# A change to a kernel

A Trainium2 kernel in Tile. Each change is traced through the code before it is run; then its result is given, and at the end why.

## The inputs

From the reference program:

~~~python
D_MODEL = 1024
BATCH = 1
SEQ = 512
DEPTH = 1
MIX_A = D_MODEL // 2
MIX_B = D_MODEL - MIX_A
CHUNK = 128
A_GROUPS = 4
A_GROUP_DIM = MIX_A // A_GROUPS
B_HEAD_DIM = 64
B_HEADS = MIX_B // B_HEAD_DIM
LORA_W = 64
LORA_A = 64
LORA_G = 160
RWKV_COLS = 3 * MIX_B + LORA_W + LORA_A + LORA_G
IN_COLS = 2 * MIX_A + RWKV_COLS
FFN_HIDDEN = ((8 * D_MODEL + 3 * 256 - 1) // (3 * 256)) * 256
ALPHA = (2 * DEPTH) ** 0.25
BETA = (8 * DEPTH) ** -0.25
LN_EPS = 1e-5
GN_EPS = 64e-5
D_MIX = D_MODEL
D_NSA = D_MIX // 2
D_CONV = D_MIX - D_NSA
HEAD_DIM = 64
N_HEADS = D_NSA // HEAD_DIM
N_KV = 2
REP = N_HEADS // N_KV
KV_W = N_KV * HEAD_DIM
N_GATES = 3 * N_HEADS
D_IN = D_NSA + 6 * KV_W + N_GATES + 3 * D_CONV
L_CMP = 32
S_CMP = 16
L_SLC = 64
N_SEL = 16
WINDOW = 512
Q_BLOCK = 128
CMP_HIDDEN = 256
CONV_W = 3
D_FF = 2816
N_BUCKETS = 32
MAX_DIST = 128
RMS_EPS = 1e-6
NEG = -1e30
FORCE_BONUS = 1e4
_drawn_inputs = setup_inputs
def setup_inputs(seed=0):
    out = dict(first_inputs(seed))
    for name, value in second_inputs(seed + 1).items():
        if name != "x":
            out[name + "_2"] = value
    return out
def setup_inputs(seed=0):
    import zlib
    import numpy as np
    out = dict(_drawn_inputs(seed))
    spreads = {}
    factors = {'b_ada': 2.867,
     'sg_ln_g': 8.0,
     'sg_ln_b': 38.459,
     'b_s': 4.264,
     'w_up': 7.739,
     'a0': 8.0,
     'k_k': 36.487,
     'k_a': 8.0,
     'lnx_g': 8.0,
     'lnx_b': 40.588,
     'pe_cmp_k_2': 3.769}
    for name, (base, spread) in spreads.items():
        noise = np.random.default_rng([zlib.crc32(name.encode()), seed]).standard_normal(out[name].shape)
        drawn = base * np.exp(spread * noise) if base else spread * noise
        out[name] = jnp.asarray(drawn.astype(out[name].dtype))
    for name, factor in factors.items():
        out[name] = (out[name] * factor).astype(out[name].dtype)
    return out
~~~

## The kernel

This version passes the check below. Parts that the changes do not touch are left out, as marked.

~~~python
import bisect
import heapq
import math
from contextlib import ExitStack, contextmanager
import numpy as np
import concourse.bass as bass
import concourse.tile as tile
from concourse import mybir
F32 = mybir.dt.float32
F32R = mybir.dt.float32r
I32 = mybir.dt.int32
AF = mybir.ActivationFunctionType
ALU = mybir.AluOpType
AX = mybir.AxisListType
PSUM = bass.MemoryType.PSUM
DRAM = bass.MemoryType.DRAM
S = 512
# ... lines 18 to 20 left out
LN_EPS = 1e-5
GN_EPS = 64e-5
RMS_EPS = 1e-6
NEG = -1e30
NFF = 22
HALVES = (slice(0, 256), slice(256, 512))
# ... lines 27 to 32 left out
VOFF = {}
_o = 0
for _n, _l in _VECS:
# ... lines 36 to 42 stand in the diff
    COFF[_n] = _o
    _o += _l
NCON = _o
def _units(w, splits):
    k, n = w.shape
    npad = -n % 128
    if npad:
        w = np.concatenate([w, np.zeros((k, npad), w.dtype)], 1)
    return np.ascontiguousarray(w.reshape(k // 128, 128, -1, 128).transpose(2, 1, 0, 3).reshape(-1, 128, k))
def _consts():
    f = np.float32
    i = np.arange(128)
    same = (i[:, None] // 64 == i[None] // 64).astype(f)
    c = {
        "ident": np.eye(128, dtype=f),
        "blk": same,
        "blkc": (np.eye(128) - same / 64).astype(f),
        "ones": np.full((128, 128), 1.0 / D, f),
        "tril": (i[:, None] <= i[None]).astype(f),
    }
# ... lines 63 to 68 stand in the diff
    y = np.arange(640)
    d = 511 - y
    dm = np.maximum(d, 1).astype(f)
    large = 16 + (np.log(dm / f(16)) / f(math.log(128 / 16)) * f(16)).astype(np.int32)
    b = np.where(d < 16, d, np.minimum(large, 31))
    hot = np.zeros((33, 640), f)
# ... lines 75 to 77 left out
    return np.ascontiguousarray(con), np.ascontiguousarray(scan), hot
def pack(inp):
    g = {k: np.asarray(v) for k, v in inp.items()}
    f = np.float32
    def col(v):
        v = v.reshape(-1)
        if v.size % 128:
            v = np.concatenate([v, np.zeros(-v.size % 128, v.dtype)])
# ... lines 86 to 90 left out
    yperm = np.concatenate([np.r_[64 * h:64 * h + 64, 64 * h + 128:64 * h + 192] for h in (0, 1, 4, 5)])
# ... lines 92 to 98 left out
    for n, l in _VECS:
# ... lines 100 to 105 left out
        assert cols[-1].shape == (128, l), (n, cols[-1].shape)
    a["vec"] = np.ascontiguousarray(np.concatenate(cols, 1))
# ... lines 108 to 137 left out
class Recorder:
# ... lines 139 to 160 left out
    def at(self, prio, ahead=15000.0):
        old, self.prio, self.ahead = (self.prio, self.ahead), prio, ahead
        yield
        self.prio, self.ahead = old
    @staticmethod
    def box(ap):
# ... lines 167 to 171 left out
        ps, pn = d[0]
# ... lines 173 to 175 left out
    def copy(self, out, in_):
        self.either(("vector", "tensor_copy", (out, in_), {}), ("scalar", "copy", (out, in_), {}))
    def either(self, *alts):
        self.add(*alts[0])
        op = self.ops[-1]
        for e, m, a, k in alts[1:]:
            op["alts"].append((e, m, a, k, self.cost(e, m, op)))
# ... lines 183 to 195 left out
        for aps, write in ((ins, False), (outs, True)):
# ... lines 197 to 203 left out
        for aps, write in ((ins, False), (outs, True)):
# ... lines 205 to 223 left out
    def cost(e, m, op):
# ... lines 225 to 242 left out
        ps = any(x.space == PSUM for x in op["ins"])
# ... lines 244 to 250 left out
        if m == "bn_stats":
            f = op["ins"][0].shape[-1]
        if m in ("tensor_scalar", "tensor_copy", "memset") and not ps and o.space != PSUM:
            return 60 + 0.53 * f + 60 * ptr
        return 65 + 1.05 * f + 60 * ptr
    def schedule(self):
        ops = self.ops
        N = len(ops)
        succ = [[] for _ in ops]
# ... lines 260 to 264 left out
        first, last = {}, {}
        for op in ops:
            for t in op["names"]:
                if t in self.tile_tag:
                    first.setdefault(t, op["n"])
                    last[t] = op["n"]
        tags = {k: [] for k in self.slots}
        for t in sorted(first, key=lambda t: (first[t], t)):
            tags[self.tile_tag[t]].append(t)
        pos, live = {}, {}
        for k, lst in tags.items():
            ends = []
            L = []
            for i, t in enumerate(lst):
                pos[t] = i
                ends = [e for e in ends if e >= first[t]] + [last[t]]
# ... lines 281 to 287 left out
        lacks = [0] * N
        uses = {}
        for op in ops:
# ... lines 291 to 296 stand in the diff
        behind = [0.0] * N
        start = [None] * N
        state = {"table": 0, "dma": 0.0, "ring": 0.0}
# ... lines 300 to 319 left out
        def regrant(k, now):
            again = True
            while again and pending[k] and free[k] > 0:
                again = False
                for item in sorted(pending[k]):
                    _, _, t, n = item
                    if t in granted:
                        pending[k].remove(item)
                        got(n, now)
                        again = True
                        break
                    if may(k, t):
                        pending[k].remove(item)
                        give(k, t)
                        got(n, now)
# ... lines 335 to 341 left out
                front[k] += 1
        def got(n, now):
            lacks[n] -= 1
# ... lines 345 to 350 stand in the diff
                push(max(now, ready_at[n]), "ready", n)
                return
            for t in need:
                pending[self.tile_tag[t]].append((ops[n]["pr"], n, t, n))
            for k in {self.tile_tag[t] for t in need}:
                push(max(now, ready_at[n]), "rel", (k, None))
# ... lines 357 to 361 left out
        while heap:
            t = heap[0][0]
            touched = set()
# ... lines 365 to 370 stand in the diff
                elif kind == "free":
                    idle[x] = True
                    touched.add(x)
                else:
                    k, tn = x
                    if tn is not None:
# ... lines 377 to 379 left out
            for e in self.ENGINES:
                if e not in touched or not idle[e]:
                    continue
                while avail[e] and start[avail[e][0][1]] is not None:
# ... lines 384 to 387 left out
                if e == "scalar":
                    best = None
                    for c in avail[e]:
                        if c[0] == pr and start[c[1]] is None:
                            s = self.table(ops[c[1]])
                            key = (0 if s in (0, state["table"]) else 1, c[1])
                            if best is None or key < best:
# ... lines 395 to 426 left out
                for y in succ[x]:
# ... lines 428 to 436 left out
                    ready_at[y] = max(ready_at[y], r)
# ... lines 438 to 445 left out
        if len(seqs) != N:
            stuck = [n for n in range(N) if start[n] is None]
# ... lines 448 to 450 left out
    def table(self, op):
        e, m, a, k, _ = op["alts"][0]
# ... lines 453 to 455 left out
    def issue(self, tc):
        seqs = self.schedule()
        with tc.manual_schedule():
            for x in seqs:
                op = self.ops[x]
                e, m, a, k, _ = op["call"]
                op["i"] = getattr(getattr(self.nc, e), m)(*a, **k)
class Net:
    NT = 72
    NW = 9
    def __init__(self, ctx, tc, a, o, tap=None):
        self.a, self.o = a, o
        self.nc = Recorder(tc.nc)
        self._tap = tap or (lambda *k: None)
        pool = lambda n, **k: ctx.enter_context(tc.tile_pool(name=n, bufs=1, **k))
# ... lines 471 to 476 stand in the diff
    def mm(self):
        self.n += 1
        return self.nc.tile(self.ps, [128, S], F32, "mm", f"mm{self.n}", 2)
    def aux(self, tag, shape=None):
        self.n += 1
        return self.nc.tile(self.ps, shape or [128, S], F32, tag, f"{tag}{self.n}", 1)
    def sm(self, shape, tag, bufs=2):
        self.n += 1
        return self.nc.tile(self.sp, shape, F32, tag, f"{tag}{self.n}", bufs)
    def const(self, shape, name):
        return self.cp.tile(shape, F32, name=name)
    def dram(self, shape, name):
        return self.dp.tile(shape, F32, name=name)
# ... lines 490 to 494 left out
    def C(self, name):
        return self.con[:, COFF[name]:COFF[name] + dict(_CONS)[name]]
    def tt(self, out, a, b, op):
        self.nc.either(("vector", "tensor_tensor", (out, a, b, op), {}), ("gpsimd", "tensor_tensor", (out, a, b, op), {}))
# ... lines 499 to 506 stand in the diff
        self.n += 1
        raw, h, l = (nc.tile(self.wp, [128, 8, 128], t, "w", f"w{self.n}{x}", self.NW) for x, t in zip("rhl", (F32, F32R, F32R)))
        with nc.at(-1):
            o = 0
            for ap in aps:
                n = ap.shape[1] // 128
                nc.sync.dma_start(raw[:, o:o + n], ap.rearrange("p (k c) -> p k c", k=n))
                o += n
            nc.scalar.copy(h[:, :o], raw[:, :o])
            self.tt(l[:, :o], raw[:, :o], h[:, :o].bitcast(F32), ALU.subtract)
        return h, l
    def passes(self, p, u, o, xs, ts, first, last):
        nc = self.nc
        h, l = u
        n = len(xs)
        for i, (w, s) in enumerate(((h, 0), (h, 1), (l, 0))):
            for k in range(n):
                nc.tensor.matmul(p, w[:, o + k], xs[k][s][:, ts], start=(first and i == 0 and k == 0),
# ... lines 525 to 527 left out
    def gemm(self, w, j, xs, k0=0, units=None, ts=slice(0, S)):
        p = self.mm()[:, 0:ts.stop - ts.start]
        nk = len(xs)
        for u, b in units or self.units(w, j, nk, k0):
            self.passes(p, u, 0, xs[b:b + 8], ts, b == 0, b + 8 >= nk)
        return p
    def gemm_halves(self, w, js, xs, epi):
        us = [self.units(w, j, len(xs)) for j in js]
        for ts in HALVES:
            for j, u in zip(js, us):
                epi(j, self.gemm(w, j, xs, units=u, ts=ts), ts)
    def gemm_tail(self, w, js, xs, epi):
# ... lines 540 to 547 stand in the diff
                    self.passes(ps[j][i], u, 0, xs[b:e], ts, b == 0, False)
        for j in js:
            us[j] = self.wload(w[j][:, 128 * cuts[2]:])
        for i, ts in enumerate(HALVES):
            for j in js:
                self.passes(ps[j][i], us[j], 0, xs[cuts[2]:], ts, False, True)
                epi(j, ps[j][i], ts)
# ... lines 555 to 561 left out
    def ada(self, c0, c1, prio=None):
        nc = self.nc
        w_ada = self.a["wada"]
        p = self.aux("tr")
        for k in range(8):
            w = [self.T(), self.T()]
            for t, c in zip(w, (c0, c1)):
                with nc.at(nc.prio if prio is None else prio, 2000.0):
# ... lines 570 to 575 left out
        p2 = self.aux("tr")
        for j in range(2):
            nc.tensor.transpose(p2[:, 128 * j:128 * j + 128], m[:, 128 * j:128 * j + 128], self.C("ident"))
        for b, c in enumerate((c0, c1)):
# ... lines 580 to 583 left out
    def start(self):
        nc, a = self.nc, self.a
        xt = [[self.T() for _ in range(2)] for _ in range(4)]
# ... lines 587 to 596 left out
        with nc.at(0):
            for t in range(4):
                st = self.sm([128, 2, 6], "st")
                for h in range(2):
                    nc.vector.bn_stats(st[:, h], xt[t][h])
                nc.vector.bn_aggr(mvs[:, t], st)
            nc.vector.tensor_scalar(rs[:, 0], mvs[:, :, 1], LN_EPS, None, ALU.add)
            self.rsqrt(rs[:, 0])
            nc.vector.scalar_tensor_tensor(rs[:, 1], mvs[:, :, 0], -1.0, rs[:, 0], ALU.mult, ALU.mult)
            for h in range(2):
                for t in range(4):
                    x, m, o = xt[t][h], rs[:, 0, t:t + 1], rs[:, 1, t:t + 1]
                    nc.either(("vector", "tensor_scalar", (x, x, m, o, ALU.mult, ALU.add), {}),
                              ("scalar", "activation", (x, x, AF.Identity), {"scale": m, "bias": o}))
        egb = self.const([128, 16], "egb")
        nc.vector.tensor_scalar(egb, self.V("emb_ln_g", 0, 16), ALPHA, None, ALU.mult)
        x0 = []
        for j in range(8):
            p = self.aux(("pz", "pg")[j % 2])
            for t in range(4):
                nc.tensor.transpose(p[:, 128 * t:128 * t + 128], xt[t][j // 4][:, 128 * (j % 4):128 * (j % 4) + 128], self.C("ident"))
            x = self.T()
            nc.scalar.activation(x, p, AF.Identity, scale=egb[:, j:j + 1], bias=egb[:, 8 + j:9 + j])
            self.tap("x0", j, x)
            x0.append(x)
        self.xd = self.dram([8, 128, S], "xd")
        sc1 = self.const([128, 8], "sc1")
        hs = []
        tiles = (20, 12, 8, 16)
        ps = [self.mm(), self.mm(), self.aux("py"), self.aux("pu")]
        for half in range(2):
            with nc.at(0):
                self.ada(512 * half, D + 512 * half, -2 + half)
            b = 4 * half
            with nc.at(-2):
                nc.vector.tensor_scalar(sc1[:, b:b + 4], self.mod[:, 8 + b:12 + b], 1.0, 1 / ALPHA, ALU.add, ALU.mult)
            with nc.at(-2):
                for j in range(b, b + 4):
                    h = self.T()
                    nc.vector.tensor_scalar(h, x0[j], sc1[:, j:j + 1], self.mod[:, j:j + 1], ALU.mult, ALU.add)
                    hs.append(self.split(h))
# ... lines 638 to 645 stand in the diff
        t = self.T()
        nc.scalar.activation(t, p, AF.Copy, scale=self.omu[:, j:j + 1])
        nc.vector.scalar_tensor_tensor(t[:, 1:], p[:, :511], self.V("mu", j), t[:, 1:], ALU.mult, ALU.add)
        return t
    def shifted(self, j, hs, sep=False):
# ... lines 651 to 654 left out
        self.nc.scalar.activation(t, p, AF.Copy, scale=self.omu[:, j:j + 1])
        self.nc.scalar.activation(u, p, AF.Copy, scale=self.V("mu", j))
        self.tt(t[:, 1:], t[:, 1:], u[:, :511], ALU.add)
        return t
    def mixing1(self, hs, ps):
# ... lines 660 to 668 left out
        ident, blk = self.C("ident"), self.C("blk")
        wc = self.const([128, 4, 16], "wc")
        H = lambda e: slice(64 * e, 64 * e + 64)
        c3 = lambda t: t.rearrange("p (c t) -> p c t", t=32)
        r8 = lambda t: t.rearrange("p (c u) -> p c u", u=64)
        wdad = self.shift(ps[0], 12)
# ... lines 675 to 677 left out
        for p in range(4):
            for src, lo, vn, out in ((th, 0, "w0", sw), (wdad, 64, "a0", sa)):
                z = self.aux(("aux", "pz", "tr")[len(sw + sa) % 3])
                nc.tensor.matmul(z, lora[lo:lo + 64, 128 * p:128 * p + 128], src[lo:lo + 64], start=True, stop=True)
                t = self.T()
                nc.scalar.activation(t, z, AF.Sigmoid, bias=self.V(vn, p))
# ... lines 684 to 688 left out
        now = lambda p, sep=False: [lambda t=t: self.shifted(t + p, hs, sep) for t in (4, 0, 8)]
# ... lines 690 to 702 left out
        with nc.at(0):
            R = self.solve(1, ntd[1])
            Y += self.chain(1, pairs, R, wc)
        with nc.at(2):
# ... lines 707 to 712 left out
            res = []
            for j in range(8):
                q = self.gemm(a["wout"], j, ya)
                r = self.T()
                nc.sync.dma_start(r, self.xd[j])
                nc.vector.scalar_tensor_tensor(r, q, self.mod[:, 16 + j:17 + j], r, ALU.mult, ALU.add)
                res.append(r)
        yb = []
        with nc.at(1):
            for p in range(4):
                yc = self.aux("pz")
                nc.tensor.matmul(yc, self.C("blkc"), Y[p], start=True, stop=True)
                sq = self.T()
                nc.scalar.activation(sq, yc, AF.Square)
                rs = self.norms(sq, "pu", 1.0 / 64, GN_EPS)
# ... lines 728 to 731 left out
                for src, op in ((bv, ALU.add), (gate, ALU.mult)):
                    t = self.T()
                    nc.sync.dma_start(t, src[p])
                    self.tt(y, y, t, op)
                self.tap("yb", p, y)
                yb.append(self.split(y))
        return ya, yb, res
    def rsqrt(self, v):
        nc = self.nc
# ... lines 741 to 753 stand in the diff
        p = self.aux(tag, [128, 8])
        for s in range(4):
            nc.tensor.matmul(p[:, 2 * s:2 * s + 2], sq[:, 128 * s:128 * s + 128], self.C("half"), start=True, stop=True)
        v = self.sm([128, 8], "nrm", 3)
        if scale is None:
            nc.vector.tensor_scalar(v, p, eps, None, ALU.max)
        else:
            nc.vector.tensor_scalar(v, p, scale, eps, ALU.mult, ALU.add)
        self.rsqrt(v)
        w = self.T()
        nc.copy(w.rearrange("p (n d) -> p n d", d=64), v[:, :, None].to_broadcast([128, 8, 64]))
        b = self.aux(tag)
        for s in range(4):
            c = slice(128 * s, 128 * s + 128)
            nc.tensor.matmul(b[:, c], w[:, c], self.C("ident"), start=True, stop=True)
# ... lines 769 to 774 stand in the diff
        p = 2 * q + b
        H = lambda e: slice(64 * e, 64 * e + 64)
# ... lines 777 to 780 left out
        W = self.sm([128, 16, 33], "w1", 2)
        Wi = self.T()
        nc.gpsimd.memset(W[:, :, 0:1], 1.0)
        nc.scalar.activation(W[:, :, 1:33], c3(cs), AF.Exp, scale=-KAPPA)
        nc.scalar.activation(Wi, cs, AF.Exp, scale=KAPPA)
# ... lines 786 to 788 left out
        sq = self.T()
        nc.scalar.activation(sq, k, AF.Square, scale=self.V("k_k", p))
        rn = self.norms(sq, "aux", None, 1e-24)
# ... lines 792 to 795 left out
        self.tt(kb, kk, sa[p], ALU.mult)
        k2 = self.T()
        nc.vector.tensor_scalar(k2, sa[p], self.V("k_a", p), oka[:, p:p + 1], ALU.mult, ALU.add)
        self.tt(k2, k2, k, ALU.mult)
        self.tap("k2", p, k2)
        P, B = [], []
        for h in range(2):
            cc = slice(8 * h, 8 * h + 8)
# ... lines 804 to 806 left out
            self.tt(B[h][:, :, b], c3(kb)[:, cc], c3(Wi)[:, cc], ALU.mult)
            self.tt(B[h][:, :, 1 - b], c3(k2)[:, cc], c3(Wi)[:, cc], ALU.mult)
        r = rf()
        self.tap("r", p, r)
        for h in range(2):
            cc = slice(8 * h, 8 * h + 8)
            self.tt(P[h][:, :, 1], c3(r)[:, cc], W[:, cc, 1:33], ALU.mult)
        half = self.C("half")
        AR, BD, G, bt = [], [], [], []
        for i in range(4):
# ... lines 817 to 825 left out
            pg = self.aux("pg")
# ... lines 827 to 829 left out
            nc.vector.tensor_tensor(gt, pg.rearrange("p (c x) -> p c x", c=4), self.C("gmask")[:, None, :].to_broadcast([128, 4, 128]), ALU.mult)
# ... lines 831 to 858 left out
        nc.tensor.matmul(sb, self.C("blk"), bq, start=True, stop=True)
# ... lines 860 to 895 left out
    def chain(self, q, pairs, R, wc):
# ... lines 897 to 899 left out
        for c in range(16):
            i, ci, h, ch = c // 4, c % 4, c // 8, c % 8
            pz = self.aux("pz", [128, 64])
# ... lines 903 to 913 left out
            pu = self.aux("pu", [128, 64])
# ... lines 915 to 931 left out
            if ch == 0:
                py = self.aux("py", [128, 2, 8, 32])
# ... lines 934 to 962 left out
    def gmlp_v(self, hs):
        nc, a = self.nc, self.a
        ident = self.C("ident")
# ... lines 966 to 977 left out
        for n in range(4):
# ... lines 979 to 981 left out
            st, mv, rs = self.sm([128, 6], "st"), self.sm([128, 2], "mv"), self.sm([128, 1], "rs")
# ... lines 983 to 1002 left out
    def gmlp(self, vnd, ud):
# ... lines 1004 to 1007 left out
        nc.gpsimd.tensor_tensor(ws4, ws4, self.C("tril")[:, None, :].to_broadcast([128, 4, 128]), ALU.mult)
        bs = self.T()
        nc.sync.dma_start(bs, a["rows"][0:1].to_broadcast([128, 512]))
# ... lines 1011 to 1016 left out
        for j in range(4):
            u = self.T()
            nc.sync.dma_start(u, ud[j])
            s = self.aux("tr")
# ... lines 1021 to 1023 left out
            nc.vector.tensor_tensor(t.rearrange("p (n t) -> p n t", n=4), s.rearrange("p (n t) -> p n t", n=4),
                                    bs[:, None, 128 * j:128 * j + 128].to_broadcast([128, 4, 128]), ALU.add)
            self.tt(t, t, u, ALU.mult)
# ... lines 1027 to 1029 left out
    def vec_prep(self):
# ... lines 1031 to 1035 left out
        nc.gpsimd.tensor_tensor(v[:, 1], v[:, 1], self.mod[:, 24:32], ALU.add)
        nc.gpsimd.tensor_scalar(v[:, 2], self.V("ln1_g", 0, 8), ALPHA, None, ALU.mult)
        nc.gpsimd.tensor_scalar(v[:, 3], self.V("ln1_b", 0, 8), ALPHA, None, ALU.mult)
# ... lines 1039 to 1127 stand in the diff
                self.passes(p, us[j // 2], 4 * (j % 2), yb, ts, True, True)
                self.ln_add(res, j, p, self.mod[:, 16 + j:17 + j], ts)
            self.ln_done(res, ts, each)
        wfi = a["wfi"]
        fs, act = [], {}
        def epi(m, p, ts):
# ... lines 1134 to 1139 left out
            if len(fs) == j:
                fs.append((self.T(F32R), self.T(F32R)))
            t = act[j][:, ts]
            nc.vector.tensor_tensor(t, t, p, ALU.mult)
            self.split(t, fs[j], ts)
# ... lines 1145 to 1150 stand in the diff
        return fs
    def block1_out(self, fs):
        nc, a = self.nc, self.a
        w = a["wfo"]
        res = []
        for j in range(8):
# ... lines 1157 to 1176 stand in the diff
        def epi(j, p, ts):
            self.ln_add(res, j, p, self.mod[:, 40 + j:41 + j], ts)
# ... lines 1179 to 1199 stand in the diff
        nc.sync.dma_start(tab, a["tab"])
        hot = [self.T(), self.T()]
        nc.sync.dma_start(hot[0][0:33], a["hot"][:, 0:512])
        nc.sync.dma_start(hot[1][0:33, 0:128], a["hot"][:, 512:640])
        row = [self.T(), self.T()]
        self.td = self.dram([8, 128, 640], "td")
        for b, (c0, n) in enumerate(((0, 512), (512, 128))):
            p = self.aux("pu")
            nc.tensor.matmul(p[0:8, :n], tab, hot[b][0:33, :n], start=True, stop=True)
            nc.vector.tensor_copy(row[b][0:8, :n], p[0:8, :n])
            nc.sync.dma_start(self.td[:, :, c0:c0 + n], row[b][0:8, None, :n].to_broadcast([8, 128, n]))
    def mixing2(self, hs):
        nc, a = self.nc, self.a
        ident = self.C("ident")
        win = a["win2"]
# ... lines 1215 to 1221 stand in the diff
        def keys(t):
            K = [self.T(F32R), self.T(F32R)]
            l = self.T(F32R)
            for g in range(2):
                nc.scalar.copy(K[g][H(g)], t[H(g)])
# ... lines 1227 to 1229 left out
        KS = {6: keys(raw[6])}
        for j in (8,):
            p = self.gemm(win, j, hs)
            t = self.T()
            nc.vector.tensor_tensor(t, p, Rm, ALU.mult)
            KS[j] = keys(t)
        SA, qf = [], []
        for j in range(4):
            p = self.gemm(win, j, hs)
            t = self.T()
            nc.vector.scalar_tensor_tensor(t, p, 0.125, Rm, ALU.mult, ALU.mult)
            A = [self.T(F32R), self.T(F32R)]
            l = self.T(F32R)
            for g in range(2):
                nc.scalar.copy(A[g][H(g)], t[H(g)])
# ... lines 1245 to 1249 left out
        for j in (7, 9):
            p = self.gemm(win, j, hs)
            t = self.T()
            nc.vector.tensor_tensor(t, p, Rm, ALU.mult)
            pt = self.aux("tr")
            for s in range(4):
                nc.tensor.transpose(pt[:, 128 * s:128 * s + 128], t[:, 128 * s:128 * s + 128], ident)
            vt = self.T()
            nc.copy(vt, pt)
# ... lines 1259 to 1270 left out
        for h in range(8):
            t = self.T()
            src = self.td[h]
# ... lines 1274 to 1304 left out
    def attend(self, i, SA, qf, KS, V, kcT, vcS, gt4, TT, os):
        nc = self.nc
        ident = self.C("ident")
        N = 128 * (i + 1)
        nv = 8 * i + 7
        ts = slice(128 * i, 128 * i + 128)
        H = lambda g: slice(64 * g, 64 * g + 64)
        po = self.aux("py")
        for g in range(2):
            pc = self.aux("aux")
# ... lines 1315 to 1328 left out
                nc.vector.tensor_scalar(ls, ls, self.C("rowm"), None, ALU.mult)
# ... lines 1330 to 1365 left out
    def compress(self, kcv):
        nc, a = self.nc, self.a
        ident = self.C("ident")
# ... lines 1369 to 1371 left out
        for i, (src, pn, wn) in enumerate(((kcv[0], "pek", "wk1"), (kcv[1], "pev", "wv1"))):
            kst = [self.T(), self.T()]
            for g in range(2):
                for par in range(2):
                    nc.sync.dma_start(kst[g][64 * par:64 * par + 64, 0:511], src[64 * g:64 * g + 64, par:511 + par])
            for hb in range(2):
                blk = self.T()
                b4 = blk.rearrange("p (l u) -> p l u", l=8)
                nc.gpsimd.memset(b4[:, :, 62:64], 0.0)
                for g in range(2):
                    kv = kst[g][:, 16 * hb:16 * hb + 496].rearrange("p (n l q) -> p l n q", l=8, q=2)[:, :, :, 0]
                    pe = self.V(pn, 8 * hb, 8)[:, :, None].to_broadcast([128, 8, 31])
                    self.tt(b4[:, :, 31 * g:31 * g + 31], kv, pe, ALU.add)
# ... lines 1385 to 1394 left out
        pt = self.aux("tr")
        for k in range(2):
            nc.tensor.transpose(pt[:, 128 * k:128 * k + 128], hs[:, 128 * k:128 * k + 128], ident)
# ... lines 1398 to 1400 left out
        kcT = self.sm([128, 32], "kcT", 1)
        vcS = self.sm([32, 2, 64], "vcS", 1)
        pk = self.aux("pg")
# ... lines 1404 to 1407 left out
        pv = self.aux("aux")
# ... lines 1409 to 1411 left out
        nc.vector.tensor_copy(vcS[0:31], pv[0:31, 0:128].rearrange("p (g d) -> p g d", g=2))
        return kcT, vcS
    def block2_ffn(self, os, y):
# ... lines 1415 to 1421 stand in the diff
            t = self.T()
            nc.sync.dma_start(t, self.x2d[j])
            x.append(t)
        Rf = self.T()
        for ts in HALVES:
            for j in range(8):
                p = self.mm()[:, :256]
# ... lines 1429 to 1436 stand in the diff
                self.tt(xj, xj, e, ALU.add)
                h, l = hs[j]
# ... lines 1439 to 1455 stand in the diff
            nc.scalar.activation(t, z, AF.Copy, scale=self.V("fconv", 88 + m))
            nc.vector.scalar_tensor_tensor(t[:, 1:], z[:, :511], self.V("fconv", 44 + m), t[:, 1:], ALU.mult, ALU.add)
            nc.vector.scalar_tensor_tensor(t[:, 2:], z[:, :510], self.V("fconv", m), t[:, 2:], ALU.mult, ALU.add)
# ... lines 1459 to 1461 left out
            else:
                self.tt(t, t, act[m - NFF], ALU.mult)
                self.tap("f2", m - NFF, t)
                fs.append(self.split(t))
        order = [m for j in range(NFF) for m in (j, NFF + j)]
        self.gemm_halves(wup, order[:3], hs, epi)
        for m in order[3:]:
            epi(m, self.gemm(wup, m, hs), slice(0, S))
        return fs
    def block2_out(self, fs):
# ... lines 1472 to 1474 left out
        for j in range(8):
            t = self.T()
# ... lines 1477 to 1497 stand in the diff
        ya, yb, res = net.mixing1(hs, ps)
        fs = net.block1_ffn(ya, yb, res)
        net.t5()
        hs = net.block1_out(fs)
        os, y = net.mixing2(hs)
        fs = net.block2_ffn(os, y)
        net.block2_out(fs)
# ... lines 1505 to 1513 left out
def kernel(**inputs):
# ... lines 1515 to 1518 left out
    a = {k: nc.dram_tensor(k, v.shape, mybir.dt.from_np(v.dtype), kind="ExternalInput").ap() for k, v in arrays.items()}
    o = {"out": nc.dram_tensor("out", (D, S), F32, kind="ExternalOutput").ap()}
# ... lines 1521 to 1523 left out
    return np.ascontiguousarray(r.results[0]["out"].T)[None]
~~~

## The check

Each version is built for the chip and then run in the instruction-level simulator with its race detector on. The run must end, and the outputs must be finite and agree with the reference within bounds. A version can fail by a data race, a semaphore race, a deadlock, NaN or inf, wrong values, a read of memory that it has not written, or a refusal by the build. The simulator fills memory that was never written with NaN and refuses most reads of bytes that still belong to an earlier tile. Tile gives a tile its slot at its first write; tiles of one tag take their slots in the order in which the code first writes them, while other ready work may be reordered; a deadlock over slots is found when the kernel is built.

## Change 1, to the kernel above

~~~diff
--- before.py
+++ after.py
@@ -36,7 +36,7 @@
     VOFF[_n] = _o
     _o += _l
 NV = _o
-_CONS = [("ident", 128), ("blk", 128), ("blkc", 128), ("ones", 128), ("tril", 128), ("gmask", 128), ("rowm", 1), ("half", 2)]
+_CONS = [("ident", 128), ("blk", 128), ("blkc", 128), ("ones", 128), ("tril", 128), ("gmask", 128), ("rowm", 1), ("half", 2), ("sel", 3)]
 COFF = {}
 _o = 0
 for _n, _l in _CONS:
@@ -63,6 +63,7 @@
     k, t = i[:, None], i[None]
     c["gmask"] = ((k // 32 % 2 == t // 32 % 2) & (k % 32 < t % 32 + t // 64)).astype(f)
     c["half"] = (i[:, None] // 64 == np.arange(2)).astype(f)
+    c["sel"] = np.stack([i % 64 == 32, i % 64 == 0, i % 32 == 0], 1).astype(f)
     c["rowm"] = (i >= 31).astype(f)[:, None]
     con = np.concatenate([c[n] for n, _ in _CONS], 1)
     scan = np.broadcast_to((np.arange(S) % 32 != 0).astype(f), (128, S))
@@ -291,6 +292,7 @@
             for t in op["names"]:
                 uses[t] = uses.get(t, 0) + 1
         heap, seq = [], 0
+        self.td, self.tr = {}, {}
         avail = {e: [] for e in self.ENGINES}
         idle = {e: True for e in avail}
         ready_at = [0.0] * N
@@ -345,6 +347,7 @@
             if lacks[n] == 0:
                 push(max(now, ready_at[n]), "ready", n)
         def deps_done(n, now):
+            self.td[n] = max(now, ready_at[n])
             need = [t for t in ops[n]["names"] if t in self.tile_tag and t not in granted]
             lacks[n] = len(need)
             if not need:
@@ -365,6 +368,7 @@
             while heap and heap[0][0] <= t + 1e-9:
                 _, _, kind, x = heapq.heappop(heap)
                 if kind == "ready":
+                    self.tr[x] = t
                     for alt in ops[x]["alts"]:
                         heapq.heappush(avail[alt[0]], (ops[x]["pr"], x))
                         touched.add(alt[0])
@@ -471,6 +475,7 @@
         self.cp, self.tp, self.wp, self.sp = pool("const"), pool("slab"), pool("w"), pool("small")
         self.ps, self.dp = pool("psum", space=PSUM), pool("scratch", space=DRAM)
         self.n = 0
+        self.st = {}
     def T(self, dt=F32):
         self.n += 1
         return self.nc.tile(self.tp, [128, S], dt, "t", f"t{self.n}", self.NT)
@@ -499,8 +504,8 @@
     def split(self, src, hl=None, ts=slice(0, S)):
         nc = self.nc
         h, l = hl or (self.T(F32R), self.T(F32R))
-        nc.scalar.copy(h[:, ts], src)
-        nc.vector.tensor_sub(l[:, ts], src, h[:, ts].bitcast(F32))
+        nc.copy(h[:, ts], src)
+        self.tt(l[:, ts], src, h[:, ts].bitcast(F32), ALU.subtract)
         return h, l
     def wload(self, *aps):
         nc = self.nc
@@ -540,8 +545,8 @@
         nk = len(xs)
         cuts = [0, 8, nk - 8, nk]
         ps, us = {}, {}
-        for j, tag in zip(js, ("aux", "pg")):
-            ps[j] = (self.mm()[:, 0:256], self.aux(tag)[:, 0:256])
+        for j, a, b in zip(js, ("aux", "pg", "tr"), (None, None, "pu")):
+            ps[j] = (self.aux(a)[:, 0:256], (self.aux(b) if b else self.mm())[:, 0:256])
             for b, e in zip(cuts[:2], cuts[1:]):
                 u = self.wload(w[j][:, 128 * b:128 * e])
                 for i, ts in enumerate(HALVES):
@@ -638,8 +643,8 @@
             for t, p in zip(tiles, ps):
                 u = self.wload(a["win"][t][:, 128 * b:128 * b + 512])
                 self.passes(p, u, 0, hs[b:b + 4], slice(0, S), half == 0, half == 1)
-        for j in range(8):
-            nc.sync.dma_start(self.xd[j], x0[j])
+        with nc.at(2):
+            self.center(x0, [self.T() for _ in range(8)], "aux")
         return hs, ps
     def shift(self, p, j):
         nc = self.nc
@@ -741,13 +746,18 @@
         n = 1
         for x in v.shape[1:]:
             n *= x
-        w = self.sm([128, 2, 8], "nw", 3)
+        w = self.sm([128, 3, 8], "nw", 3)
         y, t = w[:, 0, :n], w[:, 1, :n]
         nc.vector.tensor_scalar(y.bitcast(I32), v.bitcast(I32), -0.5, 1597463007.0, ALU.mult, ALU.add)
-        for i in range(3):
-            nc.vector.tensor_tensor(t, y, y, ALU.mult)
-            nc.vector.scalar_tensor_tensor(t, t, -0.5, v, ALU.mult, ALU.mult)
-            nc.vector.scalar_tensor_tensor(v if i == 2 else y, t, 1.5, y, ALU.add, ALU.mult)
+        nc.vector.tensor_tensor(t, y, y, ALU.mult)
+        nc.vector.tensor_tensor(t, t, v, ALU.mult)
+        u = w[:, 2, :n]
+        nc.vector.tensor_scalar(u, t, 0.37509650, -1.25137508, ALU.mult, ALU.add)
+        nc.vector.tensor_tensor(t, t, u, ALU.mult)
+        nc.vector.scalar_tensor_tensor(y, t, 1.87627971, y, ALU.add, ALU.mult)
+        nc.vector.tensor_tensor(t, y, y, ALU.mult)
+        nc.vector.scalar_tensor_tensor(t, t, -0.5, v, ALU.mult, ALU.mult)
+        nc.vector.scalar_tensor_tensor(v, t, 1.5, y, ALU.add, ALU.mult)
         return v
     def norms(self, sq, tag, scale, eps):
         nc = self.nc
@@ -769,6 +779,9 @@
         return b
     def scaled(self, out, x, m):
         self.nc.either(("scalar", "mul", (out, x, m), {}), ("vector", "tensor_scalar", (out, x, m, None, ALU.mult), {}))
+    def affine(self, out, x, m, b):
+        self.nc.either(("scalar", "activation", (out, x, AF.Identity), {"scale": m, "bias": b}),
+                       ("vector", "tensor_scalar", (out, x, m, b, ALU.mult, ALU.add), {}))
     def pair(self, q, b, krv, ntd, scan, sw, sa, oka, wc, bv):
         nc = self.nc
         ident = self.C("ident")
@@ -1039,89 +1052,97 @@
         nc.gpsimd.tensor_tensor(v[:, 4], self.V("g_mpre", 0, 8), self.V("ln2_g", 0, 8), ALU.mult)
         nc.gpsimd.tensor_tensor(v[:, 5], self.V("g_mpre", 0, 8), self.V("ln2_b", 0, 8), ALU.mult)
         self.vp = lambda i, j: v[:, i, j:j + 1]
-    def rows(self, ts, s2, s1, eps):
+    def sums(self, st, xs, n):
+        nq = st.shape[0] // 32
+        for j, x in xs:
+            q = j % nq
+            self.nc.tensor.matmul(st[32 * q:32 * q + 32], self.C("ones")[:, 0:32], x, start=j < nq, stop=j >= n - nq)
+    def stats(self, tag, j, n, x, ts, every):
+        if j == 0 and ts.start == 0:
+            self.st[tag] = [(p, []) for t in (self.aux(tag),) for p in (t[0:64, 0:256], t[64:128, 0:256])]
+        for i, h in enumerate(HALVES):
+            if ts.start <= h.start and h.stop <= ts.stop:
+                p, xs = self.st[tag][i]
+                xs.append((j, x[:, h.start - ts.start:h.stop - ts.start]))
+                if j % every == every - 1:
+                    self.sums(p, xs, n)
+                    xs.clear()
+        return self.st[tag][ts.start // 256][0]
+    def center(self, x, out, tag):
+        nc = self.nc
+        p = self.aux(tag)
+        self.sums(p, list(enumerate(x)), 8)
+        m = self.T()
+        nc.copy(m, p)
+        p = self.aux(tag)
+        nc.tensor.matmul(p, self.C("sel")[:, 2:3].to_broadcast([128, 128]), m, start=True, stop=True)
+        m = self.T()
+        nc.copy(m, p)
+        for j in range(8):
+            self.tt(out[j], x[j], m, ALU.subtract)
+            nc.sync.dma_start(self.xd[j], out[j])
+    def rows(self, ts, st, mean, eps, tag="pz"):
         nc = self.nc
         n = (ts.stop - ts.start) // 128
-        one = self.C("ones")[:, 0:1]
-        p = self.aux("tr", [128, 2, 4])
+        g = 64 * (ts.start // 256)
+        sc = self.T()[g:g + 64, :128 * n]
+        nc.copy(sc, st)
+        p = self.aux(tag, [128, 4, 2])
+        sel = self.C("sel")[g:g + 64, 0:2] if mean else self.C("sel")[g:g + 64, 2:3]
         for t in range(n):
-            c = slice(ts.start + 128 * t, ts.start + 128 * t + 128)
-            for i, s in enumerate((s2, s1)):
-                if s is not None:
-                    nc.tensor.matmul(p[:, i, t:t + 1], s[:, c], one, start=True, stop=True)
+            nc.tensor.matmul(p[:, t, 0:1 + mean], sc[:, 128 * t:128 * t + 128], sel, start=True, stop=True)
         v = self.sm([128, 3, 4], "rows", 2)
         var = v[:, 0, :n]
-        if s1 is not None:
-            nc.vector.tensor_copy(v[:, 1, :n], p[:, 1, :n])
+        if mean:
+            nc.vector.tensor_copy(v[:, 1, :n], p[:, :n, 1])
             nc.vector.scalar_tensor_tensor(v[:, 2, :n], v[:, 1, :n], -1.0, v[:, 1, :n], ALU.mult, ALU.mult)
-            nc.vector.tensor_tensor(var, p[:, 0, :n], v[:, 2, :n], ALU.add)
-            nc.vector.tensor_scalar(var, var, eps, None, ALU.add)
+            nc.vector.scalar_tensor_tensor(var, p[:, :n, 0], eps, v[:, 2, :n], ALU.add, ALU.add)
         else:
-            nc.vector.tensor_scalar(var, p[:, 0, :n], eps, None, ALU.add)
+            nc.vector.tensor_scalar(var, p[:, :n, 0], eps, None, ALU.add)
         self.rsqrt(var)
-        out = []
-        for i, tag in enumerate(("pz", "pu")[:1 if s1 is None else 2]):
+        b = self.aux(tag)
+        for i in range(1 + mean):
             if i:
                 nc.vector.tensor_tensor(v[:, 1, :n], v[:, 1, :n], var, ALU.mult)
-            b = self.aux(tag)
             for t in range(n):
-                nc.tensor.matmul(b[:, 128 * t:128 * t + 128], v[:, i, t:t + 1].to_broadcast([128, 128]), self.C("ident"), start=True, stop=True)
-            out.append(b[:, :128 * n])
-        return out if s1 is not None else out[0]
-    def ln_new(self):
-        self.ln = {"S": self.T(), "c": self.T(), "S2": self.T()}
+                o = 256 * i + 128 * t
+                nc.tensor.matmul(b[:, o:o + 128], v[:, i, t:t + 1].to_broadcast([128, 128]), self.C("ident"), start=True, stop=True)
+        return b if mean else b[:, :128 * n]
     def ln_add(self, res, j, p, gate, ts):
         nc = self.nc
-        s, c, s2 = self.ln["S"][:, ts], self.ln["c"][:, ts], self.ln["S2"][:, ts]
         e = res[j][:, ts]
         nc.vector.scalar_tensor_tensor(e, p, gate, e, ALU.mult, ALU.add)
-        if j == 0:
-            return
-        if j < 4:
-            nc.vector.tensor_tensor(s, s if j > 1 else res[0][:, ts], e, ALU.add)
-        if j < 3:
-            return
-        sq = lambda: self.T()[:, ts]
-        if j == 3:
-            n = ts.stop - ts.start
-            pm = self.aux("pz")[:, :n]
-            nc.tensor.matmul(pm, self.C("ones"), s, start=True, stop=True)
-            nc.scalar.mul(c, pm, 2.0)
-            for i in (4, 0, 1, 2, 3, 5, 6, 7):
-                self.tt(res[i][:, ts], res[i][:, ts], c, ALU.subtract)
-            nc.vector.scalar_tensor_tensor(s, c, -4.0, s, ALU.mult, ALU.add)
-            for i in range(4):
-                q = sq() if i else s2
-                nc.scalar.activation(q, res[i][:, ts], AF.Square)
-                if i:
-                    self.tt(s2, s2, q, ALU.add)
-            return
-        q = sq()
+        q = self.T()[:, :ts.stop - ts.start]
         nc.scalar.activation(q, e, AF.Square)
-        nc.vector.tensor_tensor(s, s, e, ALU.add)
-        nc.vector.tensor_tensor(s2, s2, q, ALU.add)
+        self.stats("py", 2 * j, 16, e, ts, 4)
+        self.ln = self.stats("py", 2 * j + 1, 16, q, ts, 4)
     def ln_done(self, res, ts, each):
         nc = self.nc
-        rb, db = self.rows(ts, self.ln["S2"], self.ln["S"], LN_EPS)
+        t = self.T()
+        rb, db = t[:, 0:256], t[:, 256:512]
+        b = self.rows(ts, self.ln, True, LN_EPS)
+        for i, o in enumerate((rb, db)):
+            nc.copy(o, b[:, 256 * i:256 * i + 256])
         for j in range(8):
             e = res[j][:, ts]
-            nc.vector.tensor_tensor(e, e, rb, ALU.mult)
-            nc.vector.tensor_tensor(e, e, db, ALU.subtract)
+            self.tt(e, e, rb, ALU.mult)
+            self.tt(e, e, db, ALU.subtract)
             each(j, e, ts)
+    def sum_sq(self, x, j, ts, tag):
+        q = self.T()[:, :ts.stop - ts.start]
+        self.nc.scalar.activation(q, x, AF.Square)
+        return self.stats(tag, j, 8, q, ts, 4)
     def block1_ffn(self, ya, yb, res):
         nc, a = self.nc, self.a
         w = a["wout"]
         us = [self.wload(w[2 * i][:, 512:1024], w[2 * i + 1][:, 512:1024]) for i in range(4)]
-        self.ln_new()
         hs = [(self.T(F32R), self.T(F32R)) for _ in range(8)]
         xa = [self.T() for _ in range(8)]
         def each(j, e, ts):
             h = self.T()[:, ts]
-            nc.scalar.activation(h, e, AF.Identity, scale=self.vp(0, j), bias=self.vp(1, j))
+            self.affine(h, e, self.vp(0, j), self.vp(1, j))
             self.split(h, hs[j], ts)
             nc.gpsimd.tensor_scalar(xa[j][:, ts], e, self.vp(2, j), self.vp(3, j), ALU.mult, ALU.add)
-            if ts.stop == S:
-                nc.sync.dma_start(self.xd[j], xa[j])
         for ts in HALVES:
             for j in range(8):
                 p = self.mm()[:, :256]
@@ -1145,6 +1166,8 @@
         order = [m for j in range(NFF) for m in (j, NFF + j)]
         self.gemm_halves(wfi, order[:3], hs, epi)
         for m in order[3:]:
+            if m == order[4]:
+                self.center(xa, xa, "aux")
             epi(m, self.gemm(wfi, m, hs), slice(0, S))
         for j in range(NFF):
             self.tap("f", j, act[j])
@@ -1157,20 +1180,18 @@
             r = self.T()
             nc.sync.dma_start(r, self.xd[j])
             res.append(r)
-        self.ln_new()
         hs = [(self.T(F32R), self.T(F32R)) for _ in range(8)]
         x2 = [self.T() for _ in range(8)]
-        s2 = self.T()
         self.Rm, self.Rm2 = self.T(), self.T()
         self.x2d = self.dram([8, 128, S], "x2d")
         def each(j, e, ts):
             x = x2[j][:, ts]
             h = self.T()[:, ts]
-            nc.scalar.activation(h, e, AF.Identity, scale=self.vp(4, j), bias=self.vp(5, j))
+            self.affine(h, e, self.vp(4, j), self.vp(5, j))
             self.split(h, hs[j], ts)
-            with nc.at(2):
+            with nc.at(1):
                 nc.gpsimd.tensor_scalar(x, e, self.V("ln2_g", j), self.V("ln2_b", j), ALU.mult, ALU.add)
-                self.sum_sq(s2[:, ts], x, j == 0, ts)
+                self.s2 = self.sum_sq(x, j, ts, "aux")
                 if ts.stop == S:
                     self.tap("x2", j, x2[j])
                     nc.sync.dma_start(self.x2d[j], x2[j])
@@ -1179,21 +1200,13 @@
             if j < 7:
                 return
             self.ln_done(res, ts, each)
-            r = self.rows(ts, s2, None, RMS_EPS)
+            r = self.rows(ts, self.s2, False, RMS_EPS, "pg")
             nc.scalar.copy(self.Rm[:, ts], r)
             nc.scalar.activation(self.Rm2[:, ts], r, AF.Square)
-        for j in range(6):
+        for j in range(5):
             epi(j, self.gemm(w, j, fs), slice(0, S))
-        self.gemm_tail(w, [6, 7], fs, epi)
+        self.gemm_tail(w, [5, 6, 7], fs, epi)
         return hs
-    def sum_sq(self, s2, x, first, ts):
-        nc = self.nc
-        if first:
-            nc.scalar.activation(s2, x, AF.Square)
-        else:
-            q = self.T()[:, ts]
-            nc.scalar.activation(q, x, AF.Square)
-            self.tt(s2, s2, q, ALU.add)
     def t5(self):
         nc, a = self.nc, self.a
         tab = self.sm([33, 8], "tab", 1)
@@ -1215,7 +1228,8 @@
         Rm = self.Rm
         raw = {j: self.T() for j in (4, 5, 6)}
         def epi(j, p, ts):
-            nc.vector.tensor_tensor(raw[j][:, ts], p, Rm[:, ts], ALU.mult)
+            nc.copy(raw[j][:, ts], p)
+            self.tt(raw[j][:, ts], raw[j][:, ts], Rm[:, ts], ALU.mult)
         self.gemm_halves(win, [4, 5, 6], hs, epi)
         kcT, vcS = self.compress([raw[4], raw[5]])
         H = lambda g: slice(64 * g, 64 * g + 64)
@@ -1415,7 +1429,6 @@
         nc, a = self.nc, self.a
         w = a["wout2"]
         us = [self.wload(w[2 * i][:, 0:512], w[2 * i + 1][:, 0:512]) for i in range(4)]
-        s2, s3 = self.T(), self.T()
         hs = [(self.T(F32R), self.T(F32R)) for _ in range(8)]
         x = []
         for j in range(8):
@@ -1429,8 +1442,8 @@
                 self.passes(p, us[j // 2], 4 * (j % 2), os, ts, True, True)
                 e = y[j][:, ts]
                 nc.vector.tensor_tensor(e, e, p, ALU.add)
-                self.sum_sq(s2[:, ts], e, j == 0, ts)
-            r = self.rows(ts, s2, None, RMS_EPS)
+                st = self.sum_sq(e, j, ts, "py")
+            r = self.rows(ts, st, False, RMS_EPS)
             for j in range(8):
                 e, xj = y[j][:, ts], x[j][:, ts]
                 nc.vector.scalar_tensor_tensor(e, e, self.V("g_mpost", j), r, ALU.mult, ALU.mult)
@@ -1439,17 +1452,21 @@
                 nc.scalar.activation(h[:, ts], xj, AF.Copy, scale=self.V("g_fpre", j))
                 nc.vector.scalar_tensor_tensor(l[:, ts], xj, self.V("g_fpre", j), h[:, ts].bitcast(F32), ALU.mult, ALU.subtract)
                 with nc.at(2):
-                    self.sum_sq(s3[:, ts], xj, j == 0, ts)
+                    st = self.sum_sq(xj, j, ts, "tr")
                     if ts.stop == S:
                         self.tap("x3", j, x[j])
                         nc.sync.dma_start(self.x2d[j], x[j])
-            nc.scalar.copy(Rf[:, ts], self.rows(ts, s3, None, RMS_EPS))
+            nc.scalar.copy(Rf[:, ts], self.rows(ts, st, False, RMS_EPS))
         wup = a["wup2"]
         fs, act, pc = [], {}, {}
         def epi(m, p, ts):
             if m not in pc:
                 pc[m] = self.T()
-            nc.vector.tensor_tensor(pc[m][:, ts], p, Rf[:, ts], ALU.mult)
+            if ts.stop - ts.start < S:
+                nc.copy(pc[m][:, ts], p)
+                self.tt(pc[m][:, ts], pc[m][:, ts], Rf[:, ts], ALU.mult)
+            else:
+                nc.vector.tensor_tensor(pc[m], p, Rf, ALU.mult)
             if ts.stop < S:
                 return
             t, z = self.T(), pc[m]
@@ -1477,21 +1494,20 @@
             nc.sync.dma_start(t, self.x2d[j])
             x.append(t)
             yg.append(self.T())
-        s2 = self.T()
         def epi(j, p, ts):
             nc.scalar.activation(yg[j][:, ts], p, AF.Copy, scale=self.V("g_fpost", j))
-            self.sum_sq(s2[:, ts], p, j == 0, ts)
+            st = self.sum_sq(p, j, ts, "py")
             if j < 7:
                 return
-            r = self.rows(ts, s2, None, RMS_EPS)
+            r = self.rows(ts, st, False, RMS_EPS)
             for i in range(8):
                 e = yg[i][:, ts]
                 nc.vector.tensor_tensor(e, e, r, ALU.mult)
                 self.tt(e, e, x[i][:, ts], ALU.add)
                 nc.sync.dma_start(self.o["out"][128 * i:128 * i + 128, ts], e)
-        for j in range(6):
+        for j in range(5):
             epi(j, self.gemm(w, j, fs), slice(0, S))
-        self.gemm_tail(w, [6, 7], fs, epi)
+        self.gemm_tail(w, [5, 6, 7], fs, epi)
 def trace(net):
     with net.nc.at(1):
         hs, ps = net.start()
~~~

### Trace

1. Hunks in order.
- `_CONS` gains `("sel", 3)`; `_consts` builds it as [128,3].
- `schedule` gets the dicts `td` and `tr`; `Net` gets `self.st`.
- `split`: `nc.copy`, then `self.tt`, both with engine alternatives.
- `gemm_tail`: three columns on aux/mm, pg/mm and tr/pu.
- `start`: `center(x0, ...)` on tag "aux" writes `xd`.
- `rsqrt`: `nw` becomes [128,3,8], with a cubic step and one Newton step.
- `affine`, `sums`, `stats`, `center` and a new `rows` appear; `ln_new` goes; `ln_add`, `ln_done` and `sum_sq` are rewritten.
- `block1_ffn` centers `xa` at `order[4]`; `block1_out`, `block2_ffn` and `block2_out` use PSUM statistics; `mixing2` copies before scaling.

2. Constants. `sel` columns are i%64==32, i%64==0 and i%32==0, stacked on axis 1 to [128,3]. `_CONS` drives `COFF`, `NCON` and the concatenation, so the layout agrees. Growth is 12 bytes in `con` and 32 bytes per `nw` slot, too small for a sum. The load of `con` is left out.

3. Scheduler. `self.td, self.tr = {}, {}` stands before `deps_done` and the heap loop and nothing printed reads them back. `Net.td` belongs to another object.

4. `split`. Can GpSimd get a PSUM operand through `self.tt`? Printed callers pass `h`, `y` or `t` slab tiles, all SBUF. Writing F32R from GpSimd has a model in `wload`'s `self.tt(l...)`, and VectorE wrote `l` as F32R before. `h` is written first and `l` reads `h`, a dependency the tracker sees.

5. `sums`, zero regions. For a half, `st` has 64 partitions, so nq=2. `ln_add` sends e as 2j and q as 2j+1, n=16. Index 0 starts quadrant 0, index 1 starts quadrant 1, indices 2..13 accumulate, 14 and 15 stop. Does the start of index 1 clear index 0's bits? The Trainium skill's PSUM page says a first matmul clears the bank only on the 32-partition quadrants it writes. Output partitions 32q..32q+31 are exactly one quadrant, and ones[:,0:32] gives M=32, so no stale partition remains. In `center` nq=4: j=0..3 start the four quadrants, 4..7 add. Half 1 uses partitions 64..127, hence quadrants 2 and 3, untouched by half 0. All have K=128, so no two row tiles meet in the bank. Output starts are 0/32/64/96, legal column positions by the TensorE page.

6. `stats` bookkeeping across full and half widths, in `block1_out`. j=0 with `slice(0,S)` allocates "py" and appends to both halves; index 3 (j=1) flushes, so does index 7 (j=3). j=4 leaves indices 8 and 9 pending in each list. Tail half 0, j=5: index 11 flushes 8..11; j=7 flushes 12..15. Half 1 does the same from its own list. Slices: with ts full, half 1 takes x[:,256:512]; with ts=256..512 it takes x[:,0:256] of an already sliced `e` or `q`. Pending `e` columns are changed only by `ln_done` of the same half, after index 15. For `sum_sq`, n=8: flushes at j=3 and j=7, parity split over two quadrants.

7. `rows`. g=64 for half 1; `sc` is partitions 64..127, copied from PSUM partitions 64..127, and `sel[64:128]` matches. With mean: column 0 picks partition 32 of the group (squares), column 1 partition 0 (mean), so `var = E2 + eps - mean²`. Without mean, column 2 sums partitions 0 and 32, both parities. All 64×256 elements were written, so no NaN enters. n=2: `b` offsets are 0, 128, 256, 384; `ln_done` copies 0:256 and 256:512. The first "pz" tile is last read by VectorE before `b` is written, since `b` needs `v`. No instruction has two PSUM inputs.

8. Tag overlap in `gemm_tail`. Half 0 holds aux, pg and tr; half 1 holds mm, mm and pu. The inner loop rebinds `b`, but only after `ps[j]` is built. After half 0's `epi(7)`, `ps[5][0]`, `ps[6][0]` and `ps[7][0]` have had their last read. Then `ln_done` uses pz, `each` opens "aux" for `s2`, and `rows(..., "pg")` opens pg: both free. "aux" survives through half 1, where the tail only reads mm, mm and pu. So each one-slot tag has a single live tile in code order. The weight tag peaks at 4 held plus 3 loading, 7 of 9.

9. `block2_ffn`: "py" for `e`, "tr" for `xj`, pz for `rows`. `r` stays in pz until j=7's `scalar_tensor_tensor`; the next `rows` on pz follows it. In `block2_out`, "py" plus pz; `p` in PSUM is squared by ScalarE into slab. These close without overlap.

10. Slab count against 72. `block1_out` early: fs 44, res 8, few q. In the tail: fs 16 remaining, res 8, hs 16, x2 8, Rm and Rm2 2, squares 4, a few scratch: about 60. `block2_out`: at most 44+8+8+4 plus scratch, about 66. `xa` now lives until `order[4]`, when fs is nearly empty. Fits.

11. Bank sharing between engines. ScalarE or VectorE copies `st` half 0 while TensorE may write half 1 of the same bank. Tile serializes a same-bank pair of engines within one tensor, and the quadrants differ anyway.

12. Centering. `center` copies partial means, then a broadcast `sel` column 2 sums partitions 0, 32, 64 and 96 to the full mean on every row. `xd` is read only into `res`, which goes to layer norm and is shift invariant. In place on `xa`, the subtraction follows both matmuls through `m`. The earlier read of `xd` and the new DMA write are ordered by tracked dependencies.

13. `rsqrt`. With s=v·y², y·(1.87628 − 1.25138s + 0.37510s²) is 1.00000 at s=1. From about 3% error it falls below 1e-4, then Newton takes it below 1e-8 before rounding. `u` is written before its read and n≤8 fits the row. E2−mean² cancels little because residuals are centered.

14. Remaining: `affine` takes [128,1] operands on both engines; `mixing2` and `epi` copy PSUM to slab before `self.tt`, so GpSimd sees SBUF only.

15. No fault was found. The riskiest access is the interleaved accumulation in one bank; `st[32 * q:32 * q + 32]` with `start=j < nq` closes it by keeping each group in its own quadrant. The forecast is a pass, with residual doubt over left-out lines and the slab bound.

Verdict before the run: it passes the check (chance of passing: 82 in 100).

### Result

The version passed the check.

## Why change 1 passed

A near version failed with a data race:

~~~text
PsumBankConflict: PSUM bank conflict (core 0): PE WRITE(pz855_1023) and the earlier PE WRITE(pz855_1023) both use PSUM bank 0, partitions 0-31, and nothing orders them: the earlier instruction is PE instruction #1770 and engine PE is only synchronized with PE instructions through #1761. PSUM collision: two Tensor Engine matmuls from different row tiles (stationary operands at SBUF partitions 32 and 0, tiling mode 32x128) write the same PSUM bank quadrant (partitions 0-127 and 0-127) without ordering. The PE array runs different row tiles of one tiling mode concurrently; on trn2 this is NRT error 1004 (PSUM_COLLISION) at 4 or more fp32 columns per matmul and silently wrong sums at 1-2 columns [cut]
~~~

From that version to this one (the hunks that bear on the fault; one other is left out):

~~~diff
--- before.py
+++ after.py
@@ -37,5 +37,5 @@
     _o += _l
 NV = _o
-_CONS = [("ident", 128), ("blk", 128), ("blkc", 128), ("ones", 128), ("tril", 128), ("gmask", 128), ("rowm", 1), ("half", 2), ("sel", 1)]
+_CONS = [("ident", 128), ("blk", 128), ("blkc", 128), ("ones", 128), ("tril", 128), ("gmask", 128), ("rowm", 1), ("half", 2), ("sel", 3)]
 COFF = {}
 _o = 0
@@ -64,5 +64,5 @@
     c["gmask"] = ((k // 32 % 2 == t // 32 % 2) & (k % 32 < t % 32 + t // 64)).astype(f)
     c["half"] = (i[:, None] // 64 == np.arange(2)).astype(f)
-    c["sel"] = (i % 32 == 0).astype(f)[:, None]
+    c["sel"] = np.stack([i % 64 == 32, i % 64 == 0, i % 32 == 0], 1).astype(f)
     c["rowm"] = (i >= 31).astype(f)[:, None]
     con = np.concatenate([c[n] for n, _ in _CONS], 1)
@@ -1088,18 +1088,16 @@
         sc = self.T()[g:g + 64, :128 * n]
         nc.copy(sc, st)
-        p = self.aux(tag, [128, 2, 4])
+        p = self.aux(tag, [128, 4, 2])
+        sel = self.C("sel")[g:g + 64, 0:2] if mean else self.C("sel")[g:g + 64, 2:3]
         for t in range(n):
-            for i in range(1 + mean):
-                k = slice(0, 64) if not mean else slice(32 - 32 * i, 64 - 32 * i)
-                k = slice(g + k.start, g + k.stop)
-                nc.tensor.matmul(p[:, i, t:t + 1], sc[k.start - g:k.stop - g, 128 * t:128 * t + 128], self.C("sel")[k], start=True, stop=True)
+            nc.tensor.matmul(p[:, t, 0:1 + mean], sc[:, 128 * t:128 * t + 128], sel, start=True, stop=True)
         v = self.sm([128, 3, 4], "rows", 2)
         var = v[:, 0, :n]
         if mean:
-            nc.vector.tensor_copy(v[:, 1, :n], p[:, 1, :n])
+            nc.vector.tensor_copy(v[:, 1, :n], p[:, :n, 1])
             nc.vector.scalar_tensor_tensor(v[:, 2, :n], v[:, 1, :n], -1.0, v[:, 1, :n], ALU.mult, ALU.mult)
-            nc.vector.scalar_tensor_tensor(var, p[:, 0, :n], eps, v[:, 2, :n], ALU.add, ALU.add)
+            nc.vector.scalar_tensor_tensor(var, p[:, :n, 0], eps, v[:, 2, :n], ALU.add, ALU.add)
         else:
-            nc.vector.tensor_scalar(var, p[:, 0, :n], eps, None, ALU.add)
+            nc.vector.tensor_scalar(var, p[:, :n, 0], eps, None, ALU.add)
         self.rsqrt(var)
         b = self.aux(tag)
~~~

The easiest place to break was the small gather in `rows`. Its matmuls take `sc` as stationary operand, and in one call all write columns of one PSUM tile `p`, of tag `pz` unless the caller names another.

The deciding rule is in the message and in the Trainium skill's PSUM page: TensorE matmuls from different row tiles of one tiling mode may not write one bank quadrant without ordering. Matmul queue order does not count as ordering here.

The near version, with `mean` set, cut 32-row slices: `k = slice(0, 64) if not mean else slice(32 - 32 * i, 64 - 32 * i)`. For half 0 (g = 0), i = 0 starts at partition 32 and i = 1 at partition 0. Each wrote all 128 partitions of one column of the same `p`. The message prints those start partitions, mode 32x128 and tile `pz855_1023`. The pair is two of these matmuls, since the repair rewrites them and passes; the message does not say which call or which t.

This version contracts the whole 64-row group once: `nc.tensor.matmul(p[:, t, 0:1 + mean], sc[:, 128 * t:128 * t + 128], sel, start=True, stop=True)`. The first two columns of `sel`, `i % 64 == 32` and `i % 64 == 0`, choose squares and mean, so no row split is needed. Every matmul into one `p` starts at the same g.

Between g = 0 and g = 64, and before the 128-row matmuls into `b`, VectorE reads `p` and the single slot of its tag changes tile. The simulator pass settles nothing about the chip (not run).

The trace in hindsight. The forecast was right, but the deciding risk was missed. Step 5 states the row-tile concern, "no two row tiles meet in the bank", only for `sums`, where K = 128 makes it true. Step 7 checks `rows` for matching partitions, columns and values, and never asks which row tile each matmul uses. Step 15 therefore ranks the interleaved accumulation as riskiest.

One count is false: step 12's "follows both matmuls". `center` issues nine matmuls, eight in `sums` and one with `sel`. The ordering through `m` still holds.

Steps 3 and 4 spoke only of printed lines. Step 10 was an estimate; the pass settles for this build that slab slots suffice, and that values stay within bounds.

To carry over. When small-K matmuls fill columns of one PSUM tile, list the start partition of each stationary operand: different row tiles of one tiling mode must not write one bank quadrant unordered. Contracting one common row group against selector columns removes the conflict.
